# A change to a kernel

A Trainium2 kernel in Tile. Each change is traced through the code before it is run; then its result is given, and at the end why.

## The inputs

From the reference program:

~~~python
D_MODEL = 2048
BATCH = 1
SEQ = 512
DEPTH = 1
DEC_BATCH = 8
DEC_SEQ = 4
PAST_LEN = 2048
PAGE_SIZE = 128
RMS_EPS = 1e-6
MIX_WIDTH = D_MODEL
HGRN_EXPAND = 128
HGRN_VAL_WIDTH = MIX_WIDTH // 2
HGRN_HEADS = HGRN_VAL_WIDTH // HGRN_EXPAND
HGRN_DK = HGRN_EXPAND
HGRN_DV = HGRN_VAL_WIDTH // HGRN_HEADS
HGRN_KEY_WIDTH = HGRN_HEADS * HGRN_DK
HGRN_CHUNK = 16
SWA_WIDTH = MIX_WIDTH - HGRN_VAL_WIDTH
SWA_HEAD_DIM = 64
SWA_HEADS = SWA_WIDTH // SWA_HEAD_DIM
SWA_KV_HEADS = 2
SWA_GROUP = SWA_HEADS // SWA_KV_HEADS
SWA_KV_WIDTH = SWA_KV_HEADS * SWA_HEAD_DIM
SWA_WINDOW = 128
REL_BUCKETS = 32
REL_MAX_EXACT = REL_BUCKETS // 2
REL_MAX_DIST = 128
N_MEM = 256
MEM_HEADS = 4
MEM_HEAD_DIM = 128
MEM_WIDTH = MEM_HEADS * MEM_HEAD_DIM
FFN_HIDDEN = -(-8 * D_MODEL // (3 * 256)) * 256
IN_SIZES = (HGRN_KEY_WIDTH, HGRN_KEY_WIDTH, HGRN_VAL_WIDTH, HGRN_VAL_WIDTH,
            SWA_WIDTH, SWA_KV_WIDTH, SWA_KV_WIDTH)
IN_WIDTH = sum(IN_SIZES)
~~~

The reference program's inputs, by name, type and shape:

~~~text
x_prompt: float32 [1, 512, 2048]
x_sample: float32 [8, 4, 2048]
state_hgrn: float32 [1, 8, 8, 128, 128]
cache_swa_k: float32 [1, 8, 128, 2, 64]
cache_swa_v: float32 [1, 8, 128, 2, 64]
cache_mem_k: float32 [1, 8, 256, 4, 128]
cache_mem_v: float32 [1, 8, 256, 4, 128]
mem_prompt: float32 [1, 256, 2048]
norm_mix_w: float32 [1, 2048]
w_in: float32 [1, 2048, 5376]
hgrn_lb_logits: float32 [2, 1024]
hgrn_onorm_w: float32 [1, 128]
swa_sinks: float32 [1, 16]
rel_bias: float32 [32, 16]
w_out: float32 [1, 2048, 2048]
norm_xattn_w: float32 [1, 2048]
mem_norm_w: float32 [1, 2048]
w_mq: float32 [1, 2048, 512]
w_mk: float32 [1, 2048, 512]
w_mv: float32 [1, 2048, 512]
w_mo: float32 [1, 512, 2048]
norm_ffn_w: float32 [1, 2048]
w_gate: float32 [1, 2048, 5632]
w_up: float32 [1, 2048, 5632]
w_down: float32 [1, 5632, 2048]
norm_final_w: float32 [2048]
~~~

## The kernel

This version passes the check below. Parts that the changes do not touch are left out, as marked.

~~~python
import math
from collections import deque
from contextlib import ExitStack
from itertools import chain, count, cycle
import concourse.bass as bass
import concourse.tile as tile
from concourse import mybir
from concourse._compat import with_exitstack
F32 = mybir.dt.float32
F32R = mybir.dt.float32r
U8 = mybir.dt.uint8
AF = mybir.ActivationFunctionType
# ... lines 13 to 16 left out
P = 128
D = 2048
KD = D // P
TP = 512
DB, DS = 8, 4
TS = DB * DS
TT = TP + TS
# ... lines 24 to 27 left out
NM = 256
MH = 4
MW = MH * P
# ... lines 31 to 33 left out
WCH = 8
HALF = ((0, TT // 2), (TT // 2, TT))
XH = ((0, 256), (256, TT))
KORD = tuple(range(8, 16)) + tuple(range(8))
SPLIT = ALU.subtract
@with_exitstack
def hybrid_step(ctx: ExitStack, tc: tile.TileContext, a):
    nc = tc.nc
    dma = nc.sync.dma_start
    dma2 = nc.gpsimd.dma_start
    def pool(name, bufs=1, **kw):
        return ctx.enter_context(tc.tile_pool(name=name, bufs=bufs, **kw))
    cst = pool("cst")
    wst = pool("wst", bufs=2)
    big = pool("big")
    xn_ctx = ctx.enter_context(ExitStack())
    xnp = xn_ctx.enter_context(tc.tile_pool(name="xnp", bufs=1, side="right"))
    ps_acc = pool("ps_acc", bufs=2, space=PSUM)
    ps_s = pool("ps_s", space=PSUM)
    dpool = pool("dpool", space=DRAM)
    def ps(name, tag="t"):
        return ps_s.tile([P, 512], F32, tag=tag, name=name, bufs=2 if tag == "s" else 1)
    def acc_tile(name):
        return ps_acc.tile([P, 2, 512], F32, tag="acc", name=name)
# ... lines 58 to 74 left out
    def load_vecs(rows_in, name, parts, eng):
        n = sum(x.shape[0] for _, x in parts)
        row = rows_in.tile([n, P], F32, name=name + "_row")
        r0 = 0
        for nm, src in parts:
            eng(row[r0 : r0 + src.shape[0], :], src)
            VEC[nm] = (name, r0)
            r0 += src.shape[0]
# ... lines 83 to 88 left out
    def vcol(nm, k):
        t, c = VEC[nm]
        return VT[t][:, c + k : c + k + 1]
# ... lines 92 to 94 left out
    def load_part(w, k0, n, n0, width=P):
        m = n * width
        raw = wst.tile([P, WCH * P], F32, tag="raw", name="wraw", bufs=3)
        src = w[k0 * P : (k0 + n) * P, n0 : n0 + width]
        dma(
            raw[:, :m].rearrange("p (k n) -> p k n", n=width),
            src.rearrange("(k p) n -> p k n", p=P),
        )
        hi = wst.tile([P, WCH * P], F32R, tag="hi", name="whi")
        lo = wst.tile([P, WCH * P], F32R, tag="lo", name="wlo")
        cs = [slice(j * width, (j + 1) * width) for j in range(n)]
        for s in cs if width == MW else (slice(0, m),):
            nc.scalar.copy(hi[:, s], raw[:, s])
            nc.vector.tensor_tensor(lo[:, s], raw[:, s], hi[:, s].bitcast(F32), SPLIT)
        return [(hi[:, s], lo[:, s]) for s in cs]
    def stream(w, kr0, chunks, n0, width=P):
        for c0, n in chunks:
            for j, part in enumerate(load_part(w, kr0 + c0, n, n0, width)):
                yield c0 + j, *part
    CK = ((8, 8), (0, 8))
    def gemm(acc, w, kr0, chunks, n0, xs, cols, parts=None):
        n = sum(c for _, c in chunks)
        for j, (k, hi, lo) in enumerate(parts or stream(w, kr0, chunks, n0)):
            xh, xl = xs[k][:2]
            for wt, xt, first, last in (
                (hi, xh, j == 0, False),
                (hi, xl, False, False),
                (lo, xh, False, j == n - 1),
            ):
                for i, (b, e) in enumerate(cols):
                    nc.tensor.matmul(
                        acc[:, i, : e - b], wt, xt[:, b:e], start=first, stop=last
                    )
    def halves(t):
        return t.rearrange("p (a c) -> p a c", a=2)
    def xgroups():
        out = []
        for g in range(4):
            xh = xnp.tile([P, 4, TT], F32R, tag=f"xh{g}", name=f"xh{g}")
            xl = xnp.tile([P, 4, TT], F32R, tag=f"xl{g}", name=f"xl{g}")
            out += [(xh[:, j], xl[:, j], xh, xl) for j in range(4)]
        return out
    R = big.tile([P, TT], F32, tag="R", name="R1")
# ... lines 138 to 140 left out
    xT_d = dpool.tile([P, KD, TT], F32, name="xT_d")
# ... lines 142 to 146 left out
    with tc.tile_pool(name="ini", bufs=1) as ini:
        load_vecs(ini, "vec0", [("mix", rows(a["norm_mix_w"]))], dma)
        relx = ini.tile([33, NH], F32, name="relx")
        nc.gpsimd.memset(relx[32:33], 1.0)
        dma2(relx[:32], a["rel_bias"])
        oh = ini.tile([33, 3 * P], F32, name="oh")
        dma2(oh, a["c_oh"])
# ... lines 154 to 157 left out
        dma(xsa, a["x_sample"].rearrange("b t d -> (b t) d"))
        for c in (2, 3, 0, 1):
            xas[c] = ini.tile([P, 4, DC], F32, name=f"xa{c}")
            dma(xas[c], xp[:, :, c * DC : (c + 1) * DC])
            if c == 2:
                first_w = stream(w_in, 0, CK, C_SK)
                first_part = next(first_w)
        pt = ps("xs_ps").rearrange("p (k t) -> p k t", k=KD)
        for k in range(KD):
            nc.tensor.transpose(pt[:, k], xsa[:, k * P : (k + 1) * P], ident[:TS, :TS])
        xss = ini.tile([P, KD, TS], F32, name="xss")
        nc.scalar.copy(xss, pt)
        dma2(xT_d[:, :, TP:], xss)
        xsw = ini.tile([P, KD, TS], F32, name="xsw")
        nc.vector.tensor_tensor(
            xsw, pt, vcols("mix", 0, KD)[:, :, None].to_broadcast([P, KD, TS]), ALU.mult
        )
        for g in (2, 3, 0, 1):
            _, _, xh, xl = xn1[4 * g]
            src = xsw[:, 4 * g : 4 * g + 4]
            nc.scalar.copy(xh[:, :, TP:], src)
            nc.vector.tensor_tensor(
                xl[:, :, TP:], src, xh[:, :, TP:].bitcast(F32), SPLIT
            )
        for n, k in enumerate(KORD):
            pt = ps("xt_ps", ("s", "s", "o")[n % 3])
            xa = xas[k // 4]
            for t in range(4):
                xt_ins = nc.tensor.transpose(
                    pt[:, t * P : (t + 1) * P], xa[:, t, (k % 4) * P : (k % 4 + 1) * P], ident
                )
            xh, xl = (x[:, :TP] for x in xn1[k][:2])
            xh_ins = nc.scalar.activation(xh, pt, AF.Copy, scale=vcol("mix", k))
            xl_ins = nc.vector.scalar_tensor_tensor(
                xl, pt, vcol("mix", k), xh.bitcast(F32), ALU.mult, SPLIT
            )
            xsp = ini.tile([P, TP], F32, tag="xsp", name="xsp", bufs=9)
            if n % 3 == 2:
                nc.vector.tensor_copy(xsp, pt)
            else:
                nc.scalar.copy(xsp, pt)
            spill = dma2(xT_d[:, k, :TP], xsp)
        def first_norm():
# ... lines 201 to 213 left out
            nc.vector.tensor_reduce(v1, ssp, AX.X, ALU.add)
            nc.vector.tensor_scalar(v1, v1, 1.0 / D, EPS, ALU.mult, ALU.add)
# ... lines 216 to 229 left out
            nc.vector.tensor_copy(R[:, :TP], pt)
            nc.vector.tensor_copy(R[:, TP:], pt2[:, :TS])
# ... lines 232 to 234 left out
        es_ = ini.tile([NH, 3 * P], F32, name="e_sb")
        nc.scalar.copy(es_, pe[:NH, : 3 * P])
        e_d = dpool.tile([NH, 3 * P], F32, name="e_d")
        dma2(e_d, es_)
        with tc.issue_after(xh_ins.ins), tc.issue_after(xl_ins.ins):
            first_norm()
        with tc.issue_after(spill.ins):
            mf = ini.tile([P, 8, P // 2], F32, name="mf")
            dma2(mf, a["c_masks"])
            nc.gpsimd.tensor_copy(masks, mf)
            load_vecs(
                ini,
                "vec1",
                [
                    ("xat", rows(a["norm_xattn_w"])),
                    ("mem", rows(a["mem_norm_w"])),
                    ("ffn", rows(a["norm_ffn_w"])),
                    ("fin", a["norm_final_w"].rearrange("(k p) -> k p", p=P)),
                    ("lb", rows(a["hgrn_lb_logits"])),
                    ("on", a["hgrn_onorm_w"]),
                ],
                dma2,
            )
    M = [big.tile([P, 4, TT], F32, tag=f"res{g}", name=f"mix{g}") for g in range(4)]
    def mixt(k):
        return M[k // 4][:, k % 4, :]
    def in_tile(n0, parts=None):
        acc = acc_tile("in_ps")
        gemm(acc, w_in, 0, CK, n0, xn1, HALF, parts)
        return acc[:, :, : TT // 2]
    line = deque()
    wants = deque()
    made = set()
    def parts_ahead():
        before = []
        while wants:
            w, n0, k0, n, width = wants.popleft()
            now = [(k0 + j, *p) for j, p in enumerate(load_part(w, k0, n, n0, width))]
            yield from before
            before = now
        yield from before
    wparts = parts_ahead()
    def add_in(name, n0, done):
        wants.extend((w_in, n0, k0, n, P) for k0, n in CK)
        def run():
            acc = acc_tile("in_ps")
            for j in range(KD):
                k, hi, lo = next(wparts)
                xh, xl = xn1[k][:2]
                for wt, xt, at in ((hi, xh, 0), (hi, xl, 1), (lo, xh, 2)):
                    for i, (b, e) in enumerate(HALF):
                        nc.tensor.matmul(
                            acc[:, i, : e - b], wt, xt[:, b:e],
                            start=j + at == 0, stop=j == KD - 1 and at == 2,
                        )
                    yield
            done(acc[:, :, : TT // 2])
            made.add(name)
        line.append(run())
    def draw(n):
        while n > 0 and line:
            try:
                next(line[0])
                n -= 1
            except StopIteration:
                line.popleft()
    def need(name):
        while name not in made:
            draw(1)
    HD = 64
    NB = TP // P
    def softmax(s, w, keys, n, pool_, tag):
        nm = pool_.tile([P, n], F32, tag=tag + "nm", name=tag + "nm", bufs=3)
        den = pool_.tile([P, n], F32, tag=tag + "den", name=tag + "den", bufs=3)
        nc.vector.tensor_reduce(nm, s[:, :, w], AX.X, ALU.max, negate=True)
# ... lines 310 to 319 left out
    hg_ctx = ExitStack()
    hg = hg_ctx.enter_context(tc.tile_pool(name="hg", bufs=1))
    hgs = hg_ctx.enter_context(tc.tile_pool(name="hgs", bufs=1))
    sc_ctx = ExitStack()
    sc = sc_ctx.enter_context(tc.tile_pool(name="swc", bufs=1))
    swp_ctx = ExitStack()
    sw = swp_ctx.enter_context(tc.tile_pool(name="swp", bufs=1))
    flip = sw.tile([P, P], F32, name="flip")
    dma2(flip, a["c_flip"])
    sinks = sw.tile([P, NH], F32, name="sinks")
    dma2(sinks, a["swa_sinks"].to_broadcast([P, NH]))
    kA = hg.tile([P, TT], F32, tag="q", name="kA")
    nc.vector.tensor_tensor(halves(kA), in_tile(C_SK, chain([first_part], first_w)), halves(R), ALU.mult)
    ksm = sc.tile([P, TS], F32, name="ksm")
    nc.scalar.copy(ksm, kA[:, TP:TT])
    vT = hg.tile([P, TT], F32, tag="vT", name="svT", bufs=2)
    nc.vector.tensor_tensor(halves(vT), in_tile(C_SV), halves(R), ALU.mult)
    krow, vrow = (hg.tile([P, NB, P], F32, tag=t, name=n) for t, n in (("kn", "krow"), ("vn", "vrow")))
    for dst, src in ((krow, kA), (vrow, vT)):
        pt = ps("v_ps")
        for b in range(NB):
            nc.tensor.transpose(pt[:, b * P : (b + 1) * P], src[:, b * P : (b + 1) * P], ident)
        nc.scalar.copy(dst, pt.rearrange("p (b d) -> p b d", b=NB))
    kz = sw.tile([P, KV, 2, TP], F32, name="kz")
# ... lines 344 to 352 left out
    dma2(kz[HD:, 0, 1], kz[:HD, 0, 0])
    dma2(kz[:HD, 1, 0], kz[HD:, 1, 1])
# ... lines 355 to 357 left out
    for kv in range(KV):
        c0 = HD * (1 + 2 * kv)
        nc.scalar.copy(vpad[:, :, c0 : c0 + HD], pv4[:, :, kv])
    for nm, x in (("p_swa_k", krow), ("p_swa_v", vrow)):
        dma2(a[nm][0, 0].rearrange("t v d -> t (v d)"), x[:, NB - 1])
    pn = ps("n_ps")
    nc.tensor.transpose(pn[:TS, P : 2 * P], kA[:, TP:TT], ident)
    nc.tensor.transpose(pn[:TS, 2 * P : 3 * P], vT[:, TP:TT], ident)
    knew = sc.tile([TS, P], F32, name="knew")
    nc.scalar.copy(knew, pn[:TS, P : 2 * P])
    vnew = sc.tile([P, 2, P], F32, name="vnew")
    nc.gpsimd.memset(vnew, 0.0)
    nc.scalar.copy(vnew[:TS, 0], pn[:TS, 2 * P : 3 * P])
# ... lines 371 to 373 left out
    def swa_tile(i):
        bias_of[i] = sw.tile([P, 2, 2 * P], F32, tag="bias", name="bias", bufs=2)
        src = e_d[:]
        dma2(
            bias_of[i],
            bass.AP(
                tensor=src.tensor, offset=src.offset + 2 * i * 3 * P,
# ... lines 381 to 383 left out
    def swa_q(i):
        def done(acc):
            nc.vector.scalar_tensor_tensor(
                halves(mixt(i)), acc, HD**-0.5, halves(R), ALU.mult, ALU.mult
            )
        add_in(("sq", i), C_SQ + i * P, done)
    def swa_scores(i, qb):
        kv, nk = i // 4, min(qb + 1, 2) * P
        k0 = (NB - 1 - qb) * P
        sp = ps("s_ps", "s")[:, : 2 * nk].rearrange("p (h k) -> p h k", h=2)
        nc.tensor.matmul(
            sp, mixt(i)[:, qb * P : (qb + 1) * P], kz[:, kv, :, k0 : k0 + nk],
# ... lines 396 to 401 left out
        nc.vector.tensor_tensor(s[:, :, keys], sp, bias_of[i][:, :, :nk], ALU.add)
        softmax(s, slice(0, nk + 1), keys, 2, sw, "w")
    def swa_turn(i, qb):
# ... lines 405 to 415 left out
        pT = sw.tile([P, 4, P], F32, tag="pT", name="pT", bufs=2)
        nc.scalar.copy(
# ... lines 418 to 420 left out
    def swa_values(i, qb):
        kv, nb = i // 4, min(qb + 1, 2)
        pT = p_of.pop((i, qb))
        if qb == 0:
            po_of[i] = ps("o_ps", "o")
        po = po_of[i]
        for j in range(2 * nb):
            kb, par = j // 2, j % 2
            v0 = HD * (1 + 2 * kv - par)
            nc.tensor.matmul(
                po[:, qb * P : (qb + 1) * P], vpad[:, qb - kb, v0 : v0 + P], pT[:, j],
                start=(j == 0), stop=(j == 2 * nb - 1),
            )
        if qb == NB - 1:
            nc.scalar.copy(mixt(8 + i)[:, :TP], po)
    eh = hg.tile([P, H, H], F32, name="eh")
    dma2(eh, a["c_eh"])
    m32 = hg.tile([TS, DB], F32, name="m32")
    dma2(m32, a["c_m32"])
    mq = hg.tile([P, DB, TS], F32, name="mq")
    dma2(mq, a["c_mq"])
# ... lines 442 to 453 left out
    nc.vector.tensor_scalar(hml, lb, -0.5, 0.5, ALU.mult, ALU.add)
    nc.vector.tensor_add(lb, lb, hml)
    onh = hg.tile([P, 1], F32, name="onh")
    nc.vector.tensor_scalar(onh, vcol("on", 0), 0.5, None, ALU.mult)
# ... lines 458 to 488 left out
        for nm, c0, done in (
            ("f", C_F, done_f), ("q", C_Q, done_q), ("v", C_I, done_v), ("g", C_G, done_g)
        ):
# ... lines 492 to 494 left out
    mem_ctx = ExitStack()
    keep = {}
    def others():
        yield from swa_sample()
        mkp = mem_ctx.enter_context(tc.tile_pool(name="mkp", bufs=1, side="right"))
        keep["kmT"] = mkp.tile([P, MH, NM], F32, name="kmT")
        keep["vm"] = mkp.tile([P, NMT, MW], F32, name="vm_")
        yield from memory_kv(keep["kmT"], keep["vm"])
    pieces = others()
    at = [None]
    def step(acc=None):
# ... lines 506 to 511 left out
    def add_mkv(nm):
        w = a[nm][0]
        wants.extend((w, 0, c, 2, MW) for c in range(0, KD, 2))
        def run():
# ... lines 516 to 519 left out
            for j in range(KD):
                k, hi, lo = next(wparts)
# ... lines 522 to 529 left out
    units = [(i, qb) for i in range(8) for qb in range(NB)]
# ... lines 531 to 556 left out
    def swa_sample():
# ... lines 558 to 563 left out
        ohs = sw.tile([34, DS, P + 4 * TS], F32, tag="t4", name="ohs")
# ... lines 565 to 602 left out
        qbd = sw.tile([P, DB, DS, 2, NH], F32, tag="t4", name="qbd")
        nc.gpsimd.memset(qbd, 0.0)
        for kv in range(KV):
            kr = slice(kv * HD, (kv + 1) * HD)
            for par in range(2):
                src = (sqs if kv == par else sqw)[kr, 4 * kv : 4 * kv + 4]
                src = src.rearrange("p i (j b t) -> p b j t i", b=2, t=DS)
# ... lines 610 to 620 left out
        for j2 in range(2):
            sp = ps("ss_ps", "s")[:, : 2 * (P + TS)].rearrange("p (j k) -> p j k", j=2)
# ... lines 623 to 644 left out
        pT = sw.tile([P, 2, 4, DS, 2, NH], F32, tag="t5", name="spT")
# ... lines 646 to 652 left out
        for w in range(2):
            yield
            po = ps("so_ps", "o")
# ... lines 656 to 665 left out
            for par in range(2):
                kv = par ^ w
# ... lines 668 to 678 left out
    NMT = NM // P
# ... lines 680 to 731 left out
    def hgrn_head(h):
# ... lines 733 to 746 left out
        for lv in range(8):
# ... lines 748 to 790 left out
            if lv == 2:
                tots = hgs.tile([P, DB], F32, tag="tots", name="tots")
                nc.vector.tensor_copy(tots, nt[:, TP // 4 : TT // 4])
            tot = nt
            draw(6)
        qm = hgs.tile([P, DB, TS], F32, tag="qm", name="qm")
        nc.gpsimd.tensor_tensor(
            qm, qp[:, None, TP:TT].to_broadcast([P, DB, TS]), mq, ALU.mult
        )
        need(("v", h))
        vT = heads_in["v"]
        vn = hg.tile([P, NB, P], F32, tag="vn", name="vn")
        kn = hg.tile([P, NB, P], F32, tag="kn", name="kn")
        pm = ps("hm_ps", "o")
        for j, dst, src in ((1, vn, vT), (0, kn, kp)):
            pt = ps("ht_ps")
            for b in range(NB):
                c = slice(b * P, (b + 1) * P)
                nc.tensor.transpose(pt[:, c], src[:, c], ident)
            nc.tensor.transpose(pm[:TS, j * P : (j + 1) * P], src[:, TP:TT], ident)
            nc.scalar.copy(dst, pt.rearrange("p (b t) -> p b t", b=NB))
            nc.scalar.copy(sn[:TS, j], pm[:TS, j * P : (j + 1) * P])
            draw(6)
# ... lines 814 to 822 left out
        for b in range(NB):
            c = slice(b * P, (b + 1) * P)
            nc.tensor.matmul(pk[:, c], kn[:, b], vn[:, b], start=True, stop=True)
        nc.vector.tensor_copy(S[:, 0], pk[:, :P])
        for b in range(1, NB):
            nc.vector.scalar_tensor_tensor(
                S[:, b], S[:, b - 1], tot[:, b : b + 1], pk[:, b * P : (b + 1) * P],
                ALU.mult, ALU.add,
            )
        dma2(a["p_state"][0, 0, h], S[:, NB - 1])
        po = ps("ho_ps", "s")
        for b in range(NB):
            c = slice(b * P, (b + 1) * P)
            nc.tensor.matmul(po[:, c], vn[:, b], A[:, b], start=(b == 0), stop=False)
        draw(4)
        for b in range(1, NB):
            c = slice(b * P, (b + 1) * P)
            nc.tensor.matmul(po[:, c], S[:, b - 1], qp[:, c], start=False, stop=(b == NB - 1))
# ... lines 841 to 850 left out
        nc.scalar.copy(os_, pos[:, :P])
        draw(5)
# ... lines 853 to 855 left out
        nc.scalar.activation(sq[:, :TP], po, AF.Square)
        nc.scalar.activation(sq[:, TP:], pst[:, :TS], AF.Square)
        o = mixt(h)
        nc.scalar.copy(o[:, :TP], po)
        nc.scalar.copy(o[:, TP:], pst[:, :TS])
        draw(6)
        for j in range(2):
# ... lines 863 to 868 left out
            nc.vector.tensor_tensor(
                s0[:, js], s0[:, js], pu.rearrange("p (b e) -> p b e", b=4), ALU.add
            )
            draw(6)
        dma2(a["s_state"][0, :, h].rearrange("b c e -> c b e"), s0)
        for c in (slice(0, TP), slice(TP, TT)):
# ... lines 875 to 879 left out
        need(("g", h))
# ... lines 881 to 883 left out
    while at[0] != ():
        step()
    kmT, vm_ = keep["kmT"], keep["vm"]
    hn = hg_ctx.enter_context(tc.tile_pool(name="hn", bufs=1))
    sel = hn.tile([P, H, P], F32, name="sel")
    dma2(sel, a["c_sel"])
# ... lines 890 to 892 left out
    def head_norms(r8):
        v8 = hn.tile([H, TT], F32, tag="v8", name="v8")
        nc.vector.tensor_scalar(v8, ss8, 1.0 / P, EPS, ALU.mult, ALU.add)
# ... lines 896 to 900 left out
    for g in (2, 3, 0, 1):
        for k in range(4 * g, 4 * g + 4):
            if k >= H:
                break
            x = mixt(k)
            r8 = r8s[int(k == H - 1)]
            for c in (slice(0, TP), slice(TP, TT)):
# ... lines 908 to 911 left out
        for j in range(0, 4, 2):
            _, _, xh, xl = xmix[4 * g]
            x = M[g][:, j : j + 2]
            nc.scalar.copy(xh[:, j : j + 2], x)
            nc.vector.tensor_tensor(
                xl[:, j : j + 2], x, xh[:, j : j + 2].bitcast(F32), SPLIT
            )
    X = [big.tile([P, 4, TT], F32, tag=f"res{g}", name=f"x{g}") for g in range(4)]
    def xt(k):
        return X[k // 4][:, k % 4, :]
    def sumsq(sq_sum, x, first, cols=slice(0, TT)):
        if first:
# ... lines 924 to 929 left out
    def split_w(x, k, nm, pair, cols=slice(0, TT)):
        xh, xl = pair[:2]
        nc.scalar.activation(xh[:, cols], x, AF.Copy, scale=vcol(nm, k))
        nc.vector.scalar_tensor_tensor(
            xl[:, cols], x, vcol(nm, k), xh[:, cols].bitcast(F32), ALU.mult, SPLIT
        )
    def norm_rows(out, sums):
        for (b, e), s in zip(HALF, sums):
# ... lines 938 to 941 left out
            v = small.tile([P, TT], F32, tag="nv", name="nv", bufs=1)[:, : TT // 2]
            nc.vector.tensor_scalar(v, pt, 1.0 / D, EPS, ALU.mult, ALU.add)
            t = small.tile([P, TT], F32, tag="sqt", name="nt", bufs=2)[:, : TT // 2]
            rsqrt(out[:, b:e], v, t)
    hg_ctx.close()
    post = pool("post")
    small = post
    w_out = a["w_out"][0]
    S2 = post.tile([P, TT], F32, tag="SS", name="S2")
    wo_ctx = ExitStack()
    wo = wo_ctx.enter_context(tc.tile_pool(name="wo", bufs=1))
    for o in KORD:
        xr = wo.tile([P, TT], F32, tag="xr", name="xr", bufs=2)
        dma2(xr, xT_d[:, o])
        acc = acc_tile("out_ps")
        gemm(acc, w_out, 0, CK, o * P, xmix, HALF)
        nc.vector.tensor_tensor(
            halves(xt(o)), acc[:, :, : TT // 2], halves(xr), ALU.add
        )
        sumsq(S2, xt(o), o == KORD[0])
    wo_ctx.close()
    xn2 = xgroups()
    for k in KORD:
        split_w(xt(k), k, "xat", xn2[k])
    R2 = big.tile([P, TT], F32, tag="R", name="R2")
    ox_ctx = ExitStack()
    oxp = ox_ctx.enter_context(tc.tile_pool(name="oxp", bufs=1))
    xa_ctx = ExitStack()
    xa = xa_ctx.enter_context(tc.tile_pool(name="xa", bufs=1))
# ... lines 971 to 981 stand in the diff
        den = xa.tile([P, n], F32, tag=tag + "d", name="xden", bufs=2)
        nc.vector.tensor_reduce(mx, sp, AX.X, ALU.max)
        nc.vector.tensor_scalar(mx, mx, -QS, None, ALU.mult)
        for j in range(n):
            nc.scalar.activation(
                p[:, j], sp[:, j], AF.Exp, bias=mx[:, j : j + 1], scale=QS,
                accum_out=den[:, j : j + 1],
            )
        nc.vector.reciprocal(den, den)
        for j in range(n):
            nc.vector.tensor_scalar(p[:, j], p[:, j], den[:, j : j + 1], None, ALU.mult)
    def put_ox(h, cols, src):
        for half, (b, e) in enumerate(HALF):
            c0, c1 = max(b, cols.start), min(e, cols.stop)
            if c0 < c1:
                xh, xl = (x[:, c0 - b : c1 - b] for x in ox[half][h])
                y = src[:, c0 - cols.start : c1 - cols.start]
                nc.scalar.copy(xh, y)
                nc.vector.tensor_tensor(xl, y, xh.bitcast(F32), SPLIT)
    mqx = xa.tile([P, DB, TS], F32, name="mqx")
    dma2(mqx, a["c_mq"])
# ... lines 1003 to 1022 stand in the diff
                nc.tensor.transpose(tp[:, hs], kn[:, hs], ident)
            kx = xa.tile([P, MH, P], F32, tag="kx", name="xkx", bufs=2)
            nc.scalar.copy(kx, tp.rearrange("p (h m) -> p h m", h=MH))
            return kx
        def scores(b, m, kx):
            for h in range(MH):
                nc.tensor.matmul(
                    sp[h * TS : (h + 1) * TS, m * P : (m + 1) * P], qms[:, h, b], kx[:, h],
                    start=(b == 0 and m == 0), stop=(b == DB - 1 and m == NMT - 1),
                    skip_group_check=True,
# ... lines 1033 to 1040 stand in the diff
                before = b, m, kx
        yield
        scores(*before)
        p_ = xa.tile([P, 1, NM], F32, tag="p", name="ps_", bufs=2)
        xsoftmax(p_, sp[:, None, :NM], 1, "y")
        yield
        tp = ps("xst_ps")
        for m in range(NMT):
            nc.tensor.transpose(
                tp[:, m * P : (m + 1) * P], p_[:, 0, m * P : (m + 1) * P], ident
            )
        pT = xa.tile([P, NMT, P], F32, tag="pT", name="pTs", bufs=2)
        nc.scalar.copy(pT, tp[:, : NMT * P].rearrange("p (m q) -> p m q", m=NMT))
        yield
        po = ps("xso_ps", "o")
        for b in range(DB):
            pm = xa.tile([P, NMT, MH, TS], F32, tag="pm", name="xpm", bufs=2)
            nc.gpsimd.tensor_tensor(
                pm.rearrange("p m h r -> p (m h) r"),
                pT.rearrange("p m (h r) -> p (m h) r", h=MH),
# ... lines 1061 to 1072 stand in the diff
        os_ = xa.tile([P, P], F32, name="xos")
        nc.vector.tensor_copy(os_, po[:, :P])
        tp = ps("xot_ps")
        nc.tensor.transpose(tp[:, :P], os_, ident)
        for h in range(MH):
# ... lines 1078 to 1113 stand in the diff
        xsoftmax(p_, sp, 2, "x")
    def x_turn(h, half):
        tp, p_ = ps("xt_ps"), xp_of.pop((h, half))
        for m in range(NMT):
            for t in range(2):
                nc.tensor.transpose(
                    tp[:, (2 * m + t) * P : (2 * m + t + 1) * P],
                    p_[:, t, m * P : (m + 1) * P],
                    ident,
                )
        xpT_of[h, half] = pT = xa.tile([P, NMT, 2 * P], F32, tag="pT", name="pT", bufs=2)
        nc.scalar.copy(pT, tp.rearrange("p (m q) -> p m q", m=NMT))
    def x_values(h, half):
        po, pT = ps("xo_ps", "o"), xpT_of.pop((h, half))
        for m in range(NMT):
            nc.tensor.matmul(
                po[:, : 2 * P], vm_[:, m, h * P : (h + 1) * P], pT[:, m],
                start=(m == 0), stop=(m == NMT - 1),
            )
# ... lines 1133 to 1158 stand in the diff
    def group(p, tag, name, dt=F32, shape=(P, 4, TT)):
        return p.tile(list(shape), dt, tag=tag, name=name)
    def ops_tiles(p, tag, name):
        return group(p, tag, name, F32R, (P, KH, HT))
    def split(hi, lo, src):
        return (
            nc.scalar.copy(hi, src),
            nc.vector.tensor_tensor(lo, src, hi.bitcast(F32), SPLIT),
        )
    x3_d = dpool.tile([P, KD, TT], F32, name="x3_d")
    h_d = dpool.tile([P, FF // P, TT], F32, name="h_d")
    fops = {}
    def x_ops(n, q):
        fops[q] = [ops_tiles(xnp, f"x{c}{n}", q + c) for c in "hl"]
    x_ops(0, "B11")
    x_ops(1, "B21")
    def ffn_w(out, o, t):
        nc.scalar.activation(out, xt(o)[:, t], AF.Copy, scale=vcol("ffn", o))
# ... lines 1177 to 1191 stand in the diff
                    for wt, xt_, at in ((hi, xh, 0), (hi, xl, 1), (lo, xh, 2)):
                        nc.tensor.matmul(
                            acc[:, u, :HT], wt[:, s], xt_,
                            start=k + at == 0, stop=k == MH - 1 and at == 2,
                        )
# ... lines 1197 to 1260 stand in the diff
    ap_ctx.close()
    ox_ctx.close()
    w_gate, w_up, w_down = a["w_gate"][0], a["w_up"][0], a["w_down"][0]
    ws = pool("ws")
    raws = count()
    def unit(w1, w2, n0, m, ops, done, hook=None, loaded=None, summed=None):
        c = m * P
        n = w1.shape[1]
        def load(w):
            p = ws if next(raws) % 3 == 2 else ws0
            t = p.tile([P, 2 * WCH * P], F32, tag="raw", name="sraw")
            t = t.rearrange("p (k c) -> p k c", k=n)
            dma(t, w[:, :, n0 : n0 + 2 * c])
            return t[:, :, :c], t[:, :, c:]
        def comb(x, y, op):
            t = wst.tile([P, WCH * P], F32, tag="raw", name="scomb", bufs=3)
            t = t.rearrange("p (k c) -> p k c", k=n)
            return t, nc.gpsimd.tensor_tensor(t, x, y, op)
        A11, A21 = load(w1)
        A12, A22 = load(w2)
        if loaded:
            loaded()
        S1, _ = comb(A21, A22, ALU.add)
        S2, _ = comb(S1, A11, SPLIT)
        S3, last = comb(A21, A11, SPLIT)
        if summed:
            with tc.issue_after(last.ins):
                summed()
        for i, (q, src) in enumerate((
            ("B11", A11), ("B21", A12), ("T2", S2), ("T1", S1),
            ("T3", S3), ("B22", None), ("T4", A22),
        )):
            if src is None:
                src, _ = comb(A12, S2, SPLIT)
            hi = wst.tile([P, WCH * P], F32R, tag="hi", name="shi")
            lo = wst.tile([P, WCH * P], F32R, tag="lo", name="slo")
            hi, lo = (t.rearrange("p (k c) -> p k c", k=n) for t in (hi, lo))
            ins = split(hi, lo, src)
# ... lines 1299 to 1301 left out
            xh, xl = ops(q)
            if q == "T1":
                accs = [ps("s5_ps", "s")[:, :HT] for p in range(m)]
            else:
                acc = acc_tile("s_ps")
                accs = [acc[:, p, :HT] for p in range(m)]
            for p in range(m):
                s = slice(p * P, (p + 1) * P)
                for k in range(n):
                    for wt, xt_, at in ((hi, xh, 0), (hi, xl, 1), (lo, xh, 2)):
                        nc.tensor.matmul(
                            accs[p], wt[:, k, s], xt_[:, k],
                            start=k + at == 0, stop=k == n - 1 and at == 2,
                        )
            done(q, accs if q == "T1" else acc[:, :m, :HT])
    def add(out, x, y):
        nc.vector.tensor_tensor(out, x, y, ALU.add)
    def less(out, x, y):
        nc.vector.tensor_tensor(out, x, y, SPLIT)
    def gu_unit(w, n0, c, f, *more):
        def last(y, t):
            if f is not None:
                nc.vector.tensor_tensor(y, y, f[:, t], ALU.mult)
        def done(q, acc):
            c11, c12, c21, c22 = (c[:, i, t] for i in range(2) for t in (T0, T1))
            acc = acc[0] if q == "T1" else acc[:, 0]
            if q == "B11":
                nc.scalar.copy(c11, acc)
                nc.scalar.copy(c12, acc)
            elif q == "B21":
                add(c11, c11, acc)
            elif q == "T2":
                add(c12, c12, acc)
            elif q == "T1":
                held.append(acc)
                last(c11, T0)
            elif q == "T3":
                add(c21, c12, acc)
                add(c22, c12, acc)
                less(c22, c22, held[0])
            elif q == "B22":
                add(c12, c12, acc)
                less(c12, c12, held[0])
                last(c22, T1)
            else:
                last(c12, T1)
                add(c21, c21, acc)
                last(c21, T0)
        held = []
        unit(*w, n0, 1, fops.get, done, *more)
    DN = 4
    RING = [(xnp, t) for t in ("xl0", "xh1", "xl1", "xh3", "xl3", "xh2", "xl2")]
    ring = cycle(RING)
    NBLK = FF // P // (2 * DN)
    class Block:
        def __init__(self, f0):
            self.f0 = f0
            self.hA = group(xq, "q2", "hA")
            dma(self.hA, h_d[:, f0 : f0 + DN])
            self.ops = {}
        def load(self):
            self.hB = group(xnp, "xh0", "hB")
            dma(self.hB, h_d[:, self.f0 + DN : self.f0 + 2 * DN])
        def sources(self, i):
            b11, b12, b21, b22 = (x[:, :, t] for x in (self.hA, self.hB) for t in (T0, T1))
            sub = lambda o, x, y: nc.gpsimd.tensor_tensor(o, x, y, SPLIT)
            if i == 0:
                t1 = ws.tile([P, DN, HT], F32, tag="t1", name="t1")
                self.src = dict(B11=b11, B21=b21, T2=b11, T1=t1, T3=b12, B22=b22, T4=b21)
                sub(t1, b12, b11)
            elif i == 1:
                sub(b12, b12, b22)
            elif i == 2:
                sub(b11, b11, b12)
            else:
                sub(b21, b21, b11)
        def part(self, q):
            t = group(*next(ring), "d" + q, F32R, (P, 2, DN, HT))
            self.ops[q] = t[:, 0], t[:, 1]
            split(*self.ops[q], self.src[q])
# ... lines 1382 to 1388 left out
        def late(self, i):
            if 1 <= i <= 5:
                self.part(("T2", "T1", "T3", "B22", "T4")[i - 1])
# ... lines 1392 to 1394 left out
    def gu_rest(i):
        if i:
            n = (i - 1) // 2
            q = ("T3", "B22", "T4")[n]
            if i % 2:
                fops[q] = [
                    ops_tiles(*((big, f"res{3 - 2 * n - u}") if n < 2 else (xq, f"q{u}")), q)
# ... lines 1402 to 1404 left out
            if q == "T3":
                less(late[0][:, s], late[0][:, s], late[1][:, s])
            split(*(t[:, s] for t in fops[q]), late[n][:, s])
    for j in range(FF // P // 2):
        t = group(ws, "gu", "gu") if j % 2 or j == 0 else group(xq, "q2", "gu")
        g, u = t[:, :2], t[:, 2:]
        if j == 0:
            u = group(xq, "q2", "gu")[:, 2:]
        def gate(r):
            for _ in range(r):
# ... lines 1415 to 1417 left out
        def first_gate(i):
            if i == 2:
                norm_rows(R3, S3)
# ... lines 1421 to 1433 left out
        gu_unit(wu, 2 * j * P, u, None, *((blk.early, blk.load, summed) if end else () if j else (first_gate,)))
        for t in (T0, T1):
            nc.vector.tensor_tensor(u[:, :, t], u[:, :, t], g[:, :, t], ALU.mult)
        dma2(h_d[:, 2 * j : 2 * j + 2], u)
    load_rsqrt()
    XG = tuple((big, f"res{3 - n}") for n in range(4))
    AG = ((xq, "q0"), (xq, "q1"), (ws, "gu"))
    AQ = ("B11", "T2", "T1", "T3")
    sums = []
    def load_x():
        for o4 in range(KD // 4):
            X[o4] = group(*XG[o4], f"x3{o4}")
            dma(X[o4], x3_d[:, 4 * o4 : 4 * o4 + 4])
            if o4 < 3:
                t = group(*AG[o4], "sums", F32, (P, 4, 2, HT))
# ... lines 1449 to 1466 left out
    def down_unit(b, o4, blk, *more):
        def done(q, acc):
            x = X[o4]
            x11, x12, x21, x22 = (x[:, 2 * i : 2 * i + 2, t] for i in range(2) for t in (T0, T1))
            y = dict(sums[o4], B21=x11, B22=x12, T4=x21)[q]
            for y, acc in zip((y[:, 0], y[:, 1]), acc) if q == "T1" else ((y, acc),):
                if b == 0 and q in AQ:
                    nc.scalar.copy(y, acc)
                else:
                    add(y, y, acc)
            if b == NBLK - 1 and o4 == KD // 4 - 1:
                for n in dict(B21=(0,), T2=(1,), T1=(2, 4), T3=(5,), B22=(3, 7), T4=(6,)).get(q, ()):
                    x_sum(o4, n, nc.gpsimd if n in (0, 4, 7) else nc.vector)
# ... lines 1480 to 1488 left out
    def last_h(i):
        if i == 2:
            hh, hl = group(xnp, "xh0", "hh", F32R), group(xq, "q2", "hl", F32R)
            hp.extend((hh[:, j], hl[:, j]) for j in range(nf))
        if i > 1 and i % 2 == 0 and i // 2 <= nf // 2:
            hr = ws.tile([P, 2, TT], F32, tag="t1", name="hr")
# ... lines 1495 to 1498 left out
    for b in range(NBLK):
        for o4 in range(KD // 4):
# ... lines 1501 to 1511 left out
            elif o4 and b == NBLK - 1:
                def late(i, o4=o4):
# ... lines 1514 to 1524 left out
    for half, (b0, e0) in enumerate(XH):
# ... lines 1526 to 1539 left out
        before = None
        for o in range(KD):
# ... lines 1542 to 1552 left out
            before = (o, xw)
# ... lines 1554 to 1673 left out
~~~

## The check

Each version is built for the chip and then run in the instruction-level simulator with its race detector on. The run must end, and the outputs must be finite and agree with the reference within bounds. A version can fail by a data race, a semaphore race, a deadlock, NaN or inf, wrong values, a read of memory that it has not written, or a refusal by the build. The simulator fills memory that was never written with NaN and refuses most reads of bytes that still belong to an earlier tile. Tile gives a tile its slot at its first write; tiles of one tag take their slots in the order in which the code first writes them, while other ready work may be reordered; a deadlock over slots is found when the kernel is built.

## Change 1, to the kernel above

~~~diff
--- before.py
+++ after.py
@@ -971,11 +971,8 @@
     w_mq, w_mo = a["w_mq"][0], a["w_mo"][0]
     QS = P**-0.5
     ox = [
-        [
-            [p.tile([P, TT // 2], F32R, name=f"ox{c}{h}") for c in "hl"]
-            for h in range(MH)
-        ]
-        for p in (xa, oxp)
+        [[oxp.tile([P, TT // 2], F32R, name=f"ox{c}{h}") for c in "hl"] for h in range(MH)]
+        for _ in range(2)
     ]
     def xsoftmax(p, sp, n, tag):
         mx = xa.tile([P, n], F32, tag=tag + "m", name="xmx", bufs=2)
@@ -1003,20 +1000,17 @@
     def xsample(qs):
         ck = a["cache_mem_k"][0].rearrange("b (t p) h d -> p b t (h d)", p=P)
         cv = a["cache_mem_v"][0].rearrange("b (t p) h d -> p b t (h d)", p=P)
-        vs = [
-            xnp.tile([P, 2, NMT, MW], F32, tag=t, name="xvs") for t in ("xh2", "xl2", "xh3", "xl3")
-        ]
-        for j, v in enumerate(vs):
-            dma2(v, cv[:, 2 * j : 2 * j + 2])
+        def load(src, b):
+            t = xa.tile([P, NMT, MW], F32, tag="kv", name="xkv", bufs=3)
+            dma2(t, src[:, b])
+            return t
         sp = ps("xss_ps", "s")
         qms = xa.tile([P, MH, DB, TS], F32, name="xqm")
         for h in range(MH):
             nc.gpsimd.tensor_tensor(
                 qms[:, h], qs[:, h, None].to_broadcast([P, DB, TS]), mqx, ALU.mult
             )
-        def turned(b, m):
-            kn = xa.tile([P, MW], F32, tag="kn", name="xkn", bufs=4)
-            dma(kn, ck[:, b, m])
+        def turned(kn):
             tp = ps("xk_ps")
             for h in range(MH):
                 hs = slice(h * P, (h + 1) * P)
@@ -1033,8 +1027,9 @@
                 )
         before = None
         for b in range(DB):
+            ks = load(ck, b)
             for m in range(NMT):
-                kx = turned(b, m)
+                kx = turned(ks[:, m])
                 yield
                 if before:
                     scores(*before)
@@ -1061,12 +1056,13 @@
                 mqx[:, b, None, :].to_broadcast([P, NMT * MH, TS]),
                 ALU.mult,
             )
+            vs = load(cv, b)
             for m in range(NMT):
                 for h in range(MH):
                     nc.tensor.matmul(
                         po[h * TS : (h + 1) * TS, :P],
                         pm[:, m, h],
-                        vs[b // 2][:, b % 2, m, h * P : (h + 1) * P],
+                        vs[:, m, h * P : (h + 1) * P],
                         start=(b == 0 and m == 0), stop=(b == DB - 1 and m == NMT - 1),
                     )
             yield
@@ -1078,36 +1074,34 @@
             put_ox(h, slice(TP, TT), tp[:, h * TS : (h + 1) * TS])
     qx = {}
     qs = xa.tile([P, MH, TS], F32, name="qs")
-    def add_mq(h):
+    def add_mq(h, half):
         wants.extend((w_mq, h * P, k0, n, P) for k0, n in CK)
+        b0, e0 = XH[half]
         def run():
-            acc = acc_tile("mq_ps")
+            acc = acc_tile("mq_ps")[:, 0, : e0 - b0]
             for j in range(KD):
                 k, hi, lo = next(wparts)
-                xh, xl = xn2[k][:2]
+                xh, xl = (x[:, b0:e0] for x in xn2[k][:2])
                 for wt, xt_, at in ((hi, xh, 0), (hi, xl, 1), (lo, xh, 2)):
-                    for i, (b, e) in enumerate(HALF):
-                        nc.tensor.matmul(
-                            acc[:, i, : e - b], wt, xt_[:, b:e],
-                            start=j + at == 0, stop=j == KD - 1 and at == 2,
-                        )
+                    nc.tensor.matmul(
+                        acc, wt, xt_, start=j + at == 0, stop=j == KD - 1 and at == 2
+                    )
                     yield
-            if h == 0:
+            if h + half == 1 and half:
                 norm_rows(R2, [S2[:, None, b:e] for b, e in HALF])
-            qx[h] = xa.tile([P, TT], F32, tag="qx", name="qx", bufs=2)
-            nc.vector.tensor_tensor(
-                halves(qx[h]), acc[:, :, : TT // 2], halves(R2), ALU.mult
-            )
-            nc.scalar.copy(qs[:, h], qx[h][:, TP:])
-            made.add(("mq", h))
+            q = xa.tile([P, XH[1][1] - XH[1][0]], F32, tag="qx", name="qx", bufs=3)
+            qx[h, half] = q[:, : e0 - b0]
+            nc.vector.tensor_tensor(qx[h, half], acc, R2[:, b0:e0], ALU.mult)
+            if half:
+                nc.scalar.copy(qs[:, h], q[:, 2 * P :])
+            made.add(("mq", h, half))
         line.append(run())
     xp_of, xpT_of = {}, {}
     def x_scores(h, half):
-        b0 = XH[half][0]
         sp = ps("xs_ps", "s").rearrange("p (t m) -> p t m", t=2)
         for t in range(2):
             nc.tensor.matmul(
-                sp[:, t], qx[h][:, b0 + t * P : b0 + (t + 1) * P], kmT[:, h],
+                sp[:, t], qx[h, half][:, t * P : (t + 1) * P], kmT[:, h],
                 start=True, stop=True,
             )
         xp_of[h, half] = p_ = xa.tile([P, 2, NM], F32, tag="p", name="p", bufs=2)
@@ -1133,26 +1127,25 @@
         b0 = XH[half][0]
         put_ox(h, slice(b0, b0 + 2 * P), po[:, : 2 * P])
     wparts = parts_ahead()
-    for h in range(MH):
-        add_mq(h)
-    units = [(h, half) for h in range(MH) for half in range(2)]
+    units = [(h, half) for half in (1, 0) for h in range(MH)]
+    for u in units:
+        add_mq(*u)
     pieces = xsample(qs)
-    for n, u in enumerate(units + [None]):
-        if u:
-            need(("mq", u[0]))
+    def x_more(n):
+        for _ in range(n):
+            next(pieces, None)
+    for n, u in enumerate(units):
+        need(("mq", *u))
         if n:
             x_turn(*units[n - 1])
-        if u:
-            draw(2)
-            x_scores(*u)
-        draw(9)
-        for _ in range(2 if n >= 6 else 0):
-            next(pieces, None)
+            draw(4)
+        x_scores(*u)
+        draw(14)
         if n:
             x_values(*units[n - 1])
-        draw(8)
-        for _ in range(2 if n >= 6 else 0):
-            next(pieces, None)
+        for _ in range(6 if n >= MH - 1 else 0):
+            x_more(1)
+            draw(5)
     HT = TT // 2
     KH = KD // 2
     T0, T1 = slice(0, HT), slice(HT, TT)
@@ -1177,15 +1170,12 @@
     def ffn_w_less(out, o, t, y):
         nc.vector.scalar_tensor_tensor(out, xt(o)[:, t], vcol("ffn", o), y, ALU.mult, SPLIT)
     S3 = [post.tile([P, 2, HT], F32, tag=t, name=t) for t in ("SS", "SW")]
-    def add_mo(i, half, first, done, kept=None):
-        if kept is None:
-            wants.append((w_mo, 2 * i * P, 0, MH, 2 * P))
+    def add_mo(i, half, done=None):
         def run():
+            if i not in mo_w:
+                mo_w[i] = [next(wparts) for _ in range(MH)]
             acc = acc_tile("mo_ps")
-            ws_ = []
-            for k in range(MH):
-                _, hi, lo = kept[k] if kept else next(wparts)
-                ws_.append((k, hi, lo))
+            for k, hi, lo in mo_w[i]:
                 xh, xl = ox[half][k]
                 for u in range(2):
                     s = slice(u * P, (u + 1) * P)
@@ -1197,64 +1187,64 @@
                         yield
             x = X[i // 2][:, 2 * i % 4 : 2 * i % 4 + 2, (T0, T1)[half]]
             nc.vector.tensor_tensor(x, x, acc[:, :, :HT], ALU.add)
-            if first:
+            if i == 0:
                 nc.scalar.activation(S3[half], x, AF.Square)
             else:
                 t = post.tile([P, 2, HT], F32, tag="sqt", name="sqt", bufs=2)
                 nc.scalar.activation(t, x, AF.Square)
-                nc.vector.tensor_add(S3[half], S3[half], t)
-            done(i, ws_)
+                nc.gpsimd.tensor_add(S3[half], S3[half], t)
+            if done:
+                done(i)
         line.append(run())
-    last_w = {}
-    def b_parts(i, ws_):
+    mo_w, late, before = {}, [], []
+    def t_parts(i, ts):
+        for q, t in zip(("T1", "T2"), ts):
+            split(*(t[:, i] for t in fops[q]), t)
+    def ffn_parts(i):
+        b12, b22, t4 = (t[:, i] for t in late)
+        ffn_w(b12, 2 * i, T1)
+        ffn_w(b22, 2 * i + 1, T1)
         for u, q in enumerate(("B11", "B21")):
             o = 2 * i + u
-            x = xt(o)[:, T0]
             hi, lo = (t[:, i] for t in fops[q])
             ffn_w(hi, o, T0)
             nc.vector.scalar_tensor_tensor(
-                lo, x, vcol("ffn", o), hi.bitcast(F32), ALU.mult, SPLIT
-            )
-        if i >= KH - 2:
-            last_w[i] = ws_
-    wparts = parts_ahead()
-    for i in range(KH):
-        add_mo(i, 0, i == 0, b_parts)
-    while line:
-        draw(7)
-        next(pieces, None)
-    for _ in pieces:
-        pass
-    xa_ctx.close()
-    mem_ctx.close()
-    xq = ctx.enter_context(tc.tile_pool(name="xq", bufs=1, side="right"))
-    ws0 = ctx.enter_context(tc.tile_pool(name="ws0", bufs=2, side="right"))
-    late = [group(xq, f"q{n}", f"f{n}", F32, (P, KH, HT)) for n in range(3)]
-    ap_ctx = ExitStack()
-    ap = ap_ctx.enter_context(tc.tile_pool(name="ap", bufs=2))
-    def t_parts(i, ts):
-        for q, t in zip(("T1", "T2"), ts):
-            split(*(t[:, i] for t in fops[q]), t)
-    x_ops(2, "T1")
-    x_ops(3, "T2")
-    before = []
-    def t_late(i, _):
-        b12, b22, t4 = (t[:, i] for t in late)
-        t1, t2 = (ap.tile([P, HT], F32, tag=t, name=t) for t in ("t1", "t2"))
-        ffn_w(b12, 2 * i, T1)
-        ffn_w(b22, 2 * i + 1, T1)
+                lo, xt(o)[:, T0], vcol("ffn", o), hi.bitcast(F32), ALU.mult, SPLIT
+            )
+        t1 = ap.tile([P, HT], F32, tag="t1", name="t1", bufs=2)
+        t2 = ap.tile([P, HT], F32, tag="t2", name="t2")
         ffn_w_less(t1, 2 * i, T0, b12)
         nc.gpsimd.tensor_tensor(t2, b22, t1, ALU.add)
         ffn_w_less(t4, 2 * i + 1, T0, t2)
         if before:
             t_parts(*before.pop())
         before.append((i, (t1, t2)))
-        if i == KH - 1 or i < KH - 2 and i % 2 == 0:
-            dma2(x3_d[:, 2 * (i & ~1) : 2 * (i & ~1) + 4], X[i // 2])
+        if i % 2:
+            dma2(x3_d[:, 2 * i - 2 : 2 * i + 2], X[i // 2])
+    for i in range(KH):
+        wants.append((w_mo, 2 * i * P, 0, MH, 2 * P))
     wparts = parts_ahead()
-    order = (KH - 2, KH - 1, *reversed(range(KH - 2)))
-    for i in order:
-        add_mo(i, 1, i == order[0], t_late, last_w.get(i))
+    add_mo(0, 1)
+    add_mo(1, 1)
+    x_turn(*units[-1])
+    while next(pieces, 0) is None:
+        pass
+    draw(14)
+    x_values(*units[-1])
+    xa_ctx.close()
+    mem_ctx.close()
+    xq = ctx.enter_context(tc.tile_pool(name="xq", bufs=1, side="right"))
+    late += [group(xq, f"q{n}", f"f{n}", F32, (P, KH, HT)) for n in range(3)]
+    ws0 = ctx.enter_context(tc.tile_pool(name="ws0", bufs=2, side="right"))
+    ap_ctx = ExitStack()
+    ap = ap_ctx.enter_context(tc.tile_pool(name="ap", bufs=1))
+    add_mo(0, 0, ffn_parts)
+    add_mo(1, 0, ffn_parts)
+    for i in range(2, KH):
+        add_mo(i, 1)
+        add_mo(i, 0, ffn_parts)
+    x_ops(2, "T1")
+    x_ops(3, "T2")
     while line:
         draw(1)
     t_parts(*before.pop())
~~~

### Trace

Step 1. Hunks in order.
- `ox`: both halves now come from `oxp`, with no `tag`, named `f"ox{c}{h}"`. Before, half 0 came from `xa` and half 1 from `oxp`.
- `xsample` loads: the four `xvs` tiles in xnp tags go; `load` uses xa tag "kv" with bufs=3. `turned` takes a slice of that tile.
- `add_mq(h, half)`: one bank of `acc`, columns `XH[half]`; "qx" gets bufs=3 and 288 columns; `qs` is filled on half 1.
- Unit loop: half 1 units first, `xsample` stepped from n=3.
- `add_mo`: `mo_w` caches weights over two halves; the S3 add moves to gpsimd.
- `ffn_parts` merges two routines; ap tag "t2" has one buffer.
- Tail: the first two mo units are queued before `xa` closes; the rest follow in half pairs.

Step 2. `add_mq` by numbers. Half 1 is columns 256 to 544, 288 fp32 wide, inside one 512-column bank. The Trainium skill's PSUM page limits one matmul output to one 2 KiB bank, and 1152 B fits. `q[:, 2 * P :]` is 32 columns, equal to TS. R2 is written under `if h + half == 1 and half`, which is h=0, half=1, the first unit in `units`, so it precedes every read. Each run yields 48 times. `need` goes one yield into the next run, and 48 further draws at n≥3 put it at most about one run ahead; three "qx" slots cover that.

Step 3. Is `qs` complete when `xsample` first reads it? The first `next(pieces)` is at n=3, after `need(("mq", 3, 1))`. All four half-1 runs have written `qs[:, h]`. Closed by `6 if n >= MH - 1 else 0`.

Step 4. PSUM slots with `xsample` interleaved. It has 16 yields in the score loop, one each before the last scores, after the softmax and after the turn, then 8 in the value loop: 27 yields and a 28th call to end. Calls 1–6 fall at n=3, 7–12 at n=4, 13–18 at n=5, 19–24 at n=6, 25–30 at n=7.
- Its "s" tile lives from call 2 to call 18. `x_scores` at n=4 and n=5 can take the second "s" slot, each released after its softmax, since slots come from a free pool.
- Its "o" tile is first written in call 20 and read in call 28. At n=7 `x_values(units[6])` wants the single "o" slot before call 25 in code order. Does the sample's remainder need that `x_values`? Calls 25–28 need "pm", "kv", `pT` and the "t" slot; none comes from `x_values(units[6])`. Ready work may pass, so there is no cycle.

Step 5. Tags "p" and "pT" have two slots. At call 18, p of unit 5 and the sample's p are live; `x_turn(units[5])` precedes `x_scores(units[6])`, so a slot is free. For "pT", unit 5's is released by `x_values` at n=6, before unit 6's is written. No cycle.

Step 6. Weights in `mo_w`. Tag "hi" has two slots. Run (0,1) loads w0 and w1; run (1,1) issues the load of w2, while w0 is still due in run (0,0). w2's `hi` must wait for (0,0). Run (0,0) needs w0, `acc` and `ox[0]`; it does not need w2. By itself this has no cycle. Run (2,1) loads w3 after (1,0) has used w1, and later trips are alike.

Step 7. "t2" with one buffer: `t2` of trip i is written before `t_parts(*before.pop())` reads `t2` of trip i-1. That reading needs only trip i-1's tiles and `fops`, so it can be reordered ahead of the new write. `fops["T1"]` and `late` are set before `while line` draws any `ffn_parts`. No cycle.

Step 8. Now the `ox` tiles. Which tag does an untagged tile have? In the passing code, eight such tiles stood in one bufs=1 pool, made in a comprehension with no variable, and all were live at once because every mo unit loops over all `ox[half][k]`, hi and lo. They needed distinct slots, so the name must serve as the tag; consistently, repeated tiles elsewhere carry an explicit tag. Formerly the name "oxh0" occurred once in `xa` and once in `oxp`. Now `for _ in range(2)` creates "oxh0" twice in `oxp`, with bufs=1. The name does not include the half. So `ox[0][0][0]` and `ox[1][0][0]` share one slot, and likewise for all eight names.

Step 9. Following the shared slot. The first `put_ox` is for unit (0, half 1), columns 256 to 512.
- HALF 0: c0=256, c1=272, so `nc.scalar.copy(xh, y)` first-writes `ox[0][0]`, which takes the "oxh0" slot.
- HALF 1: c0=272, c1=512, so the next copy first-writes `ox[1][0]`, tag "oxh0" again. It must wait for `ox[0][0]`'s release.

The release depends on all accessors of `ox[0][0]`. These include the half-0 unit's `put_ox` and matmuls of every `add_mo(i, 0)` run for i=0 to 7, since each run loops over `ox[half][k]`.

Step 10. Can those readers finish without `ox[1]`? Run (0,0) writes an "acc" tile, first written after those of (0,1) and (1,1). Tiles of one tag are first-written in code order, and the first matmul of (0,1) reads `ox[1][0]`. So (0,0)'s acc waits for (0,1), which waits for `ox[1][0]`, which waits for the release of `ox[0][0]`, which waits for (0,0). The cycle is closed. The weights give a second one: w2's `hi` needs w0's slot, and w0 is read by run (0,1), which needs `ox[1]`; runs (2,0) to (7,0), readers of `ox[0]`, cannot start. Reordering breaks neither cycle.

Step 11. Remaining places. The gpsimd add `nc.gpsimd.tensor_add(S3[half], S3[half], t)` has SBUF operands only; the Trainium skill's PSUM page bars GpSimd from PSUM, and S3 and `t` are in `post`. `xT_d` and `x3_d` use is otherwise as before: `i % 2` stores columns `2 * i - 2 : 2 * i + 2`, four tiles, after both i's of a group. `while next(pieces, 0) is None` ends on 0. With the shared tag, space in `oxp` does not grow.

Step 12. Weighing. The only fault found is the duplicate name in `oxp`. It holds on every schedule, because the two halves must both be live while the acc order puts half 1's reader before half 0's. Stale data is not expected, since the slot is withheld until release. The forecast is that the build finds a deadlock over slots at the second write in the first `put_ox`. The remaining doubt is whether the builder gives same-named untagged tiles separate slots; the rule that untagged loop tiles share speaks against it.

Verdict before the run: it deadlocks (chance of passing: 12 in 100).

### Result

The version deadlocked.

~~~text
DeadlockException: Deadlock detected!
Tile oxh0_10089 (needed by I-10320, InstTensorCopy from kernel.py::996) is waiting for a slot of tag 'oxh0' (without tag= or offset=, a tile's tag is its name) of pool 'oxp' (bufs=1); all of that tag's slots are held by oxh0_10081.
Tile xo_ps_10406 (needed by I-10407, InstMatmult from kernel.py::1123) is waiting for a slot of tag 'o' of pool 'ps_s' (bufs=1); all of that tag's slots are held by xo_ps_10315.
Tile pT_10624 (needed by I-10625, InstTensorCopy from kernel.py::1119) is waiting for a slot of tag 'pT' (without tag= or offset=, a tile's tag is its name) of pool 'xa' (bufs=2); all of that tag's slots are held by pT_10373, pT_10464.
Tile xkv_10828 (needed by I-10829, InstDMACopy from kernel.py::1005) is waiting for a slot of tag 'kv' of pool 'xa' (bufs=3); all of that tag's slots are held by xkv_10668, xkv_10708, xkv_10742.
Tile xk_ps_10670 (needed by I-10671, InstMatmult from kernel.py::1017) is waiting for a slot of tag 't' of pool 'ps_s' (bufs=1); all of that tag's slots are held by xt_ps_10619.
Tile xs_ps_11080 (needed by I-11081, InstMatmult from kernel.py::1103) is waiting for a slot of tag 's' of pool 'ps_s' (bufs=2); all of that tag's slots are held by xs_ps_10944, xss_ps_10504.
Tile whi_11225 (needed by I-11227, InstTensorCopy from kernel.py::107) is waiting for a slot of tag 'hi' of pool 'wst' (bufs=2); all of that tag's slots are held by whi_11163, whi_11169.
Tile wraw_11500 (needed by I-11501, InstDMACopy from kernel.py::99) is waiting for a slot of tag 'raw' of pool 'wst' (bufs=3); all of that tag's slots are held by wraw_11223, wraw_11341, wraw_11420.
If the tiles on a line above must be live at the same time, raise bufs= for their tag or give some of them another tag.
  line 1660, in kernel: with tile.TileContext(nc) as tc:
~~~

## Trying a fix

Steps 8 to 10 found this fault. In the message, oxh0_10089 is the second half's tile, first written by the copy at line 996, and oxh0_10081 the first half's, which holds the one `oxp` slot. Each half needs its own name.

~~~diff
--- before.py
+++ after.py
@@ -972,6 +972,6 @@
     QS = P**-0.5
     ox = [
-        [[oxp.tile([P, TT // 2], F32R, name=f"ox{c}{h}") for c in "hl"] for h in range(MH)]
-        for _ in range(2)
+        [[oxp.tile([P, TT // 2], F32R, name=f"ox{c}{h}_{i}") for c in "hl"] for h in range(MH)]
+        for i in range(2)
     ]
     def xsoftmax(p, sp, n, tag):
~~~

Sixteen names give sixteen slots, so both halves stay live and the other waits can drain. The new cost is space: `oxp` grows from 8704 to 17408 bytes per partition. With `ap` at 3264 that makes 20672, under the 21248 that `ws` takes once both are closed. With `xa` and `mkp` it comes to about 62080, under the 63744 of `xq`, `ws0` and `ws`. A hidden order fault around the single "t2" slot remains the main risk. Chance of passing: 84 in 100.

The patched version passed the check.

The pass confirms that separate names per half cure the fault in the build and the simulator; the patched version was not run on a chip. It also shows that neither the larger `oxp` nor the single "t2" slot stops the build, but it does not prove the forecast's byte totals. The patch adds no order and gives up only 8704 bytes per partition. `bufs=2` on the `oxp.tile` call is another place to mend.

## Why change 1 failed

The rule that decides the case is that a tile's tag is its name where neither `tag=` nor `offset=` is given, and a tag has only the slots that `bufs` grants; the message states it. Two tiles of one name that must be live together therefore need two slots. Before the change, `for p in (xa, oxp)` made each name once per pool, so the two halves never shared a tag.

On a chip. The build stops while the instructions are being ordered, so no program exists and nothing reaches a chip.

The trace in hindsight. The forecast was right, by the real cause. Steps 8 to 10 decided it.

One detail is false. Step 4 says the sample's "s" tile lives "from call 2". Call 2 finds `before` still None, so the first `scores` runs in call 3; the end at call 18 is right, and the conclusion does not change.

Step 8 inferred the naming rule, and the message states it, which settles the doubt in step 12. The findings of no cycle in steps 4 to 7 are borne out by the patched version: only the names were changed, and it passed. The second cycle in step 10 is no separate fault: in the patched version w2 still waits for w0's `hi` slot, and that wait closed a cycle only through the slots that the two halves of `ox` shared.

To carry over. When tiles made in a comprehension are moved from two pools into one, check that every untagged name is still unique within that pool, or that `bufs` covers all tiles of that name live together.
